# A change to a kernel

A Trainium2 kernel in raw Bass. Each change is traced through the code before it is run; then its result is given, and at the end why.

## The inputs

From the reference program:

~~~python
D_MODEL = 1024
BATCH = 1
SEQ = 256
DEPTH = 2
GRID_W = 64
NA_HEADS = 8
NA_HEAD_DIM = 64
NA_WIDTH = NA_HEADS * NA_HEAD_DIM
NA_WIN_R = 8
NA_WIN_C = 16
DA_HEADS = 4
DA_HEAD_DIM = 64
DA_V_DIM = 2 * DA_HEAD_DIM
DA_WIDTH = DA_HEADS * DA_V_DIM
MIX_WIDTH = NA_WIDTH + DA_WIDTH
IN_COLS = 4 * NA_WIDTH + 4 * DA_WIDTH
Q_BLOCK = 128
T5_BUCKETS = 32
T5_MAX_EXACT = 8
T5_MAX_DIST = 128
NORM_EPS = 1e-6
SUBLN_EPS = 1e-5
N_A_LAYERS = DEPTH // 2
N_B_LAYERS = DEPTH - N_A_LAYERS
POOL_WINDOWS = (2, 4, 8, 16)
N_POOL_GROUPS = len(POOL_WINDOWS)
POOL_GROUP = D_MODEL // N_POOL_GROUPS
HEAD_DIM = 128
N_HEADS = D_MODEL // HEAD_DIM
MOBA_BLOCK = 256
MOBA_TOPK = 3
Q_CHUNK = 64
D_FF = ((8 * D_MODEL // 3 + 255) // 256) * 256
ROPE_THETA = 10000.0
EPS = 1e-6
N_SUBLAYERS = 3
N_MOD = 3 * N_SUBLAYERS
MACARON_WEIGHT = 0.5
_drawn_inputs = setup_inputs
def setup_inputs(seed=0):
    out = dict(first_inputs(seed))
    for name, value in second_inputs(seed + 1).items():
        if name != "x":
            out[name + "_2"] = value
    return out
def setup_inputs(seed=0):
    import zlib
    import numpy as np
    out = dict(_drawn_inputs(seed))
    spreads = {}
    factors = {'norm_g': 5.13,
     'na_rpb': 4.675,
     'subln_g': 8.0,
     'final_g': 4.998,
     'kv_norm_2': 5.571,
     'k_norm_2': 8.0,
     'q_norm_2': 8.0}
    for name, (base, spread) in spreads.items():
        noise = np.random.default_rng([zlib.crc32(name.encode()), seed]).standard_normal(out[name].shape)
        drawn = base * np.exp(spread * noise) if base else spread * noise
        out[name] = __import__('jax').numpy.asarray(drawn.astype(out[name].dtype))
    for name, factor in factors.items():
        out[name] = (out[name] * factor).astype(out[name].dtype)
    return out
~~~

## The kernel

This version passes the check below. Parts that the changes do not touch are left out, as marked.

~~~python
import math
from contextlib import ExitStack
import numpy as np
import concourse.bass as bass
from concourse import mybir
ALU = mybir.AluOpType
ACT = mybir.ActivationFunctionType
AX = mybir.AxisListType
F32 = mybir.dt.float32
F32R = mybir.dt.float32r
P = 128
D = 1024
T = 256
NT = T // P
KC = D // P
DEPTH = 2
HEADS_NA, DH_NA = 8, 64
HEADS_DA, DV_DA = 4, 128
GRID_W, WIN_R, WIN_C = 64, 8, 16
GRID_R = T // GRID_W
QB = 64
DFF = 2816
GC = 256
NG = DFF // GC
NH, DH = 8, 128
UNIT = 2048
LOW_PIECE = 512
X_AWAY, X_BACK = 13, 25
RAW, RING = 6, 4
BIASES = 2
EPS, SUB_EPS = 1e-6, 1e-5
NEG = -1e30
N_VEC = 20
FOLDS = ((0, 1), (2, 3, 4, 5), (6, 7), (8, 9, 10), (11, 12, 13), (14, 15, 16), (17, 18), (19,))
QUAD = 32
QUIET = (("pool", ("up", 0, 1)), ("kv", ("up", 1, 0)))
ADA_RING = 4
ACT_T = {8: 0, 10: 1, **{4 * g + 2: g - 1 for g in range(3, NG)}}
K_MEAN, K_T = {7: 0, 12: 1}, {19: 0, 23: 1}
ROW_STORES = {("up", 0, 0): {28: ("down", 0, 0), 32: "pool_scale", 36: "pool_shift", 40: "pool"},
              ("up", 0, 1): {40: ("down", 0, 1)}, ("up", 1, 0): {40: ("down", 1, 0), 42: "o"},
              ("up", 1, 1): {40: ("down", 1, 1)}}
WARM_UP = (3, 1)
SUM_STEPS = (5, 7, 9, 11, 12, 14, 15, 18, 22, 31)
POOL_IN = (0, 5, 7, 9, 10, 11, 12, 13, 14, 15)
POOL_UP = (0, *range(5, 2 * NG, 2))
POOL_UP_FIRST = {(0, 0): (1,), (0, 1): (1, 2)}
POOL_KV = (0,)
POOL_OUT = (0, 1)
POOL_Q = (0,)
POOL_O = (0, 1, 2)
POOL_DOWN = (1, 3, 5, 7)
JOB_BANKS = (4, 5, 6)
ADA_BANK = 7
W_IN_ORDER = (2048, 2560, 3072, 0, 512, 1024, 3584, 1536)
IN_GROUPS = (("q", "b"), ("k", "b"), ("v", "b"), ("q", "a"), ("k", "a"), ("v", "a"), ("g", "b"), ("g", "a"))
class Signals:
    def __init__(self, ctx, nc, known):
        self.ctx, self.nc, self.known = ctx, nc, known
        self.sems, self.count, self.seen = {}, {}, {}
    def sem(self, kind):
        if kind not in self.sems:
            self.sems[kind] = self.ctx.enter_context(self.nc.semaphore(kind))
        return self.sems[kind]
    def inc(self, kind, *key):
        self.count[kind] = self.count.get(kind, 0) + 1
        assert (kind, key) not in self.seen, (kind, key)
        self.seen[kind, key] = self.count[kind]
        return self.sem(kind), 1
    def same(self, kind, key, other, other_key):
        self.seen[kind, key] = (other, self.seen[other, other_key])
    def at(self, kind, *key):
        assert not self.known or (kind, key) in self.known, (kind, key)
        value = self.known.get((kind, key), 1)
# ... lines 75 to 77 left out
class Banks:
    def __init__(self, known):
        self.known, self.given = known, {}
    def __getitem__(self, key):
        return self.known.get(key, 0)
    def __setitem__(self, key, bank):
        self.given[key] = bank
def weight_units(w_in, w_out, ffn_in, ffn_out, pool_w, w_kv, w_q, w_o):
# ... lines 86 to 97 left out
    def ffn(layer, i):
        column_groups(("up", layer, i), ffn_in[layer, i],
                      [((g * GC, (g + 1) * GC), (DFF + g * GC, DFF + (g + 1) * GC)) for g in range(NG)])
# ... lines 101 to 108 left out
    column_groups("kv", w_kv, [((c, c + 512),) for c in range(0, 2 * D, 512)])
    ffn(1, 0)
    column_groups("q", w_q[0], [((c, c + 512),) for c in range(0, D, 512)])
# ... lines 112 to 126 left out
def column_fill(s):
    if s < 8:
        return {4: 4, 6: 5}.get(s)
    return {0: 2 * (s // 4) + 2, 1: 2 * (s // 4) + 3}.get(s % 4)
def program(nc, known, x_in, w_in, w_out, ffn_in, ffn_out, pool_w, w_kv, w_q, w_o, ada_w, kv_ada_w,
# ... lines 132 to 135 left out
    vec_src = ([(ada_w[0], i * D) for i in range(9)] + [(kv_ada_w, 0), (kv_ada_w, D)]
               + [(ada_w[1], i * D) for i in range(9)])
# ... lines 138 to 143 left out
    for name in (("down", 0, 0), ("down", 0, 1)):
        load[first[name]:first[name] + NG - 4] = 1.5
# ... lines 146 to 157 left out
    for n, vecs in enumerate(FOLDS):
        e = half_end(vecs[-1], 1)
        if e < first["up", 0, 0]:
            layer = int(e >= first["in", 1])
            s = min(s for s in SUM_STEPS if s >= fill_step(e - first["in", layer]) + 2 + (e - first["in", layer] == 8) and (layer, s) not in taken)
            taken.add((layer, s))
            sum_step[layer, s] = [n]
            continue
        for a, b, wait in ((*QUIET[0], 3), (*QUIET[1], 1), (("up", 0, 0), ("up", 0, 0), 5)):
            if first[a] - 4 <= e < first[b] + wait:
                e = first[b] + wait + (wait > 1 and first[b] + wait in sum_unit.values())
        sum_unit[n] = e
    def up_sum(e):
        for layer in range(DEPTH):
            for i in range(2):
                k = e - first["up", layer, i]
                if 0 <= k < 2 * NG:
                    return ("up", layer, i), 4 + k if k < 4 else 4 * (k // 2) + 2 + k % 2
        return None
    vec_end = [sum_unit.get(n, 0) + 4 for n, vecs in enumerate(FOLDS) for _ in vecs]
    with ExitStack() as ctx:
        S = Signals(ctx, nc, known.get("signals", {}))
        job_bank, acc_bank = Banks(known.get("jobs", {})), Banks(known.get("accs", {}))
        def sb(name, shape, dt=F32, where=None):
            return (where or ctx).enter_context(nc.sbuf_tensor(name, shape, dt))
        with ExitStack() as in_place:
            raw = sb("raw", [P, RAW, UNIT], where=in_place)
        w_lo = sb("w_lo", [P, RAW, UNIT], F32R)
        w_hi = sb("w_hi", [P, RING, UNIT], F32R)
        ada_raw = sb("ada_raw", [P, ADA_RING, 2, 512])
        ada_acc = sb("ada_acc", [P, 512])
        parts = sb("parts", [P, 2, 4, D // QUAD])
        fold = sb("fold", [P, P])
        x = sb("x", [P, NT, D])
        hn = sb("hn", [P, NT, D])
        h_hi = sb("h_hi", [P, KC, T], F32R)
        h_lo = sb("h_lo", [P, KC, T], F32R)
        row = sb("row", [P, D])
        ident = sb("ident", [P, P])
        gcols = sb("gcols", [P, 10, KC])
        bcols = sb("bcols", [P, N_VEC, KC])
        mods = sb("mods", [P, N_VEC, KC])
        mod_lines = sb("mod_lines", [KC, 2, P])
        ccol = sb("ccol", [P, 3, KC])
        poolc = sb("poolc", [P, KC])
        lamr = sb("lamr", [P, DEPTH, 4, DH_NA])
        stat = sb("stat", [P, 64])
        minus_half = sb("minus_half", [P, 2 * NH])
        qk_norm = sb("qk_norm", [P, 2, DH])
        trig = sb("trig", [P, NT, 2, DH // 2])
        trig_w = sb("trig_w", [P, 2, NT, 4, DH // 2])
        pool_gate = trig_w.rearrange("p w t i d -> p (w t i d)")
        qk_stage = hn[:, :, 0:512]
        ffn_tanh = hn[:, 0, 0:512].rearrange("p (t c) -> p t c", t=NT)
        ffn_gate = hn[:, 0, 512:1024].rearrange("p (t c) -> p t c", t=NT)
        ffn_act = hn[:, 1, :].rearrange("p (r t c) -> p r t c", r=2, t=NT)
        with ExitStack() as one:
            qT = {b: sb(f"q{b}T", [P, 4, T], where=one) for b in "ab"}
            kT = {b: sb(f"k{b}T", [P, 4, T], where=one) for b in "ab"}
            vv = {b: sb(f"v{b}", [P, NT, 512], where=one) for b in "ab"}
            gg = {b: sb(f"g{b}", [P, NT, 512], where=one) for b in "ab"}
            lg1 = sb("lg1", [P, 2, NT, T], where=one)
            pr1 = sb("pr1", [P, 4, NT, T], where=one)
            pT1 = sb("pT1", [P, 2, NT, T], where=one)
            bias1 = sb("bias1", [P, BIASES, NT, T], where=one)
            yn_hi = sb("yn_hi", [P, 4, T], F32R, one)
            yn_lo = sb("yn_lo", [P, 4, T], F32R, one)
            subc = sb("subc", [P, DEPTH, KC], where=one)
            lamt = sb("lamt", [P, DEPTH, 8], where=one)
        with ExitStack() as early:
            pool_rows = sb("pool_rows", [P, 2, D], where=early)
            bands = sb("bands", [P, 4, 3, P], where=early)
        kvT = sb("kvT", [P, NH, T])
        kvv = sb("kvv", [P, NT, D])
        with ExitStack() as two:
            a_hi = sb("a_hi", [P, DFF // P, T], F32R, two)
            a_lo = sb("a_lo", [P, DFF // P, T], F32R, two)
        with ExitStack() as three:
            x_hat01 = sb("x_hat01", [P, NT, D], where=three)
        with ExitStack() as four:
            q2T = sb("q2T", [P, NH, T], where=four)
            qk = sb("qk", [P, NT, D], where=four)
            rot = sb("rot", [P, NT, D], where=four)
# ... lines 241 to 252 left out
        mod_rows = nc.dram_tensor("mod_rows", (len(ROWS), D), F32, kind="Internal").ap()
# ... lines 254 to 263 left out
        first_consts = [(ident[:], identity), (gcols[:], norm_cols)]
# ... lines 265 to 268 left out
        x_rows = nc.dram_tensor("x_rows", (T, D), F32, kind="Internal").ap()
# ... lines 270 to 279 left out
        def bank(b, n=1):
            return ps[:, b:b + n, :].rearrange("p b c -> p (b c)")
# ... lines 282 to 287 left out
        for layer in range(DEPTH):
            pool_units |= {first["in", layer] + k for k in POOL_IN}
            pool_units |= {first["out", layer] + k for k in POOL_OUT}
            for i in range(2):
                pool_units |= {first["up", layer, i] + k for k in (*POOL_UP, *POOL_UP_FIRST.get((layer, i), ()))}
# ... lines 293 to 306 left out
        def short_work(layer, s):
            work = [("ada_reduce", n) for n in sum_step.get((layer, s - 1), [])]
# ... lines 309 to 318 left out
            work += [("ada", n) for n in sum_step.get((layer, s), [])]
# ... lines 320 to 335 left out
        def norm_cols_of(name):
            col, vecs = NORMS[name]
            if vecs is None:
# ... lines 339 to 343 left out
        def _(sp):
            sp.dma_start(x[:, 0, :], x_in[0:P, :]).then_inc(x_in_sem[0], 16)
            for u in range(NU):
# ... lines 347 to 349 left out
                into = raw[:, u % RAW, :].rearrange("p (k n) -> p k n", k=parts[0].shape[1])
                at = 0
                if u == 0:
                    for k in range(0, 4, 2):
                        sp.dma_start(into[:, k:k + 2, :], parts[0][:, k:k + 2, :]).then_inc(
                            raw_in[0] if k else half_in, 16)
                for part in parts if u else ():
                    n = part.shape[2]
                    sp.dma_start(into[:, :, at:at + n], part).then_inc(raw_in[u % RAW], 16)
# ... lines 359 to 361 left out
                if u == 3:
                    for to, src in consts:
                        sp.dma_start(to, src).then_inc(const_in, 16)
# ... lines 365 to 385 left out
        def _(pool):
# ... lines 387 to 409 left out
            def link(ins):
                n = S.count.get("pool_chain", 0)
                ins.then_inc(*S.inc("pool_chain", n))
                pool.wait_ge(S.sem("pool_chain"), n + 1)
            def rope_keys(g):
                pool.wait_ge(*S.at("kv_copied", g))
                pool.wait_ge(*S.at("trig_ready"))
                for t in range(NT):
                    src = qk[:, t, g * 512:(g + 1) * 512].rearrange("p (h d) -> p h d", d=DH)
# ... lines 419 to 422 left out
                    x1, x2, o1, o2 = src[:, :, 0:half], src[:, :, half:DH], dst[:, :, 0:half], dst[:, :, half:DH]
# ... lines 424 to 437 left out
            def low_parts(name, upto=None):
                u0 = first[name]
                n = {"in": 16, "up": 2 * NG, "down": NG, "k": 8, "q": 4, "o": 4}[name[0]]
                for u in range(u0, u0 + n if upto is None else u0 + upto + 1):
# ... lines 442 to 505 left out
        def _(act):
# ... lines 507 to 516 left out
            def norm_stat(name, t, squares=hn):
# ... lines 518 to 520 left out
            def norm_scale(name, t, into=hn):
                act.wait_ge(*S.at("rsqrt_ready", name, t))
                act.wait_ge(*S.at("squares_ready", name, t))
                act.activation(into[:, t, :], x[:, t, :], ACT.Copy, scale=st(t)).then_inc(
# ... lines 525 to 531 left out
            def stage_second(name, t, scale, shift, part, kind="xT_done"):
# ... lines 533 to 535 left out
                for k in (2 * part, 2 * part + 1):
                    kk = 4 + k
                    block_ = bank(b)[:, k * P:(k + 1) * P]
                    ins = act.activation(block_, block_, ACT.Identity, scale=scale[:, kk:kk + 1],
                                         bias=shift[:, kk:kk + 1] if shift is not None else 0.0)
# ... lines 541 to 552 left out
            def norm(name, last, front=norm_front):
# ... lines 554 to 561 left out
                if shift is not None:
# ... lines 563 to 570 left out
            def copy_pT(into, b, width, *key):
                act.wait_ge(*S.at("pT_done", *key))
                act.activation(into, bank(b)[:, 0:width], ACT.Copy).then_inc(*S.inc("pT_ready", *key))
# ... lines 574 to 583 left out
            def row_load(name, into=row):
                act.wait_ge(row_out[name], 16)
                act.dma_start(into[:], row_of[name].broadcast_to([P, D])).then_inc(row_in[name], 16)
# ... lines 587 to 591 left out
            def load_bias(i):
# ... lines 593 to 595 left out
                into, src = (near_bias(i), na_bias[layer, h]) if kind == "na" else (bias1[:, i % BIASES], t5_bias[h])
                act.dma_start(into, src).then_inc(bias_in[i % BIASES], 16)
            for into, src in first_consts:
                act.dma_start(into, src).then_inc(first_in, 16)
# ... lines 600 to 612 left out
            def encoder_work(layer, s):
                for what, i in short_work(layer, s):
# ... lines 615 to 622 left out
                    elif what == "da_out":
# ... lines 624 to 627 left out
                        act.activation(hn[:, :, 512 + i * P:512 + (i + 1) * P],
# ... lines 629 to 648 left out
            def first_norm():
# ... lines 650 to 667 left out
                for t in range(NT):
                    act.wait_ge(x_in_sem[t], 16)
                    act.activation(hn[:, t, :], x[:, t, :], ACT.Square, accum_out=st(t)).then_inc(
# ... lines 671 to 673 left out
            for layer in range(DEPTH):
# ... lines 675 to 686 left out
                for s in range(32):
                    for g in range(8):
                        if s == group_end(g):
# ... lines 690 to 694 left out
                            def evacuate(into, fn=ACT.Copy, at=0, scale=1.0):
                                if layer:
                                    return act.activation(into, ps[:, b:b + 2, :], fn, scale=scale)
                                for t in range(NT):
                                    ins = act.activation(into[:, t, :], bank(b + t), fn, scale=st(at + t))
# ... lines 700 to 713 left out
                if layer == DEPTH - 1:
                    act.dma_start(row[:], final_row.broadcast_to([P, D])).then_inc(row_in["final"], 16)
# ... lines 716 to 722 left out
            def final_front(name, t):
                def stat():
                    final_stat(name, t)
                def scaled():
                    act.wait_ge(*S.at("x_ready", "f00", t))
                    act.wait_ge(*S.at("rsqrt_ready", "f00", t))
                    act.activation(hn[:, t, :], hn[:, t, :], ACT.Copy, scale=st(2 + t)).then_inc(
# ... lines 730 to 733 left out
            def final_stat(name, t):
                act.wait_ge(*S.at("x_ready", "fin", t))
                if t:
                    act.wait_ge(*S.at("squares_ready", "f00", 0))
                act.activation(squares_of_x, x[:, t, :], ACT.Square, accum_out=st(t)).then_inc(
                    *S.inc("squares_ready", "fin", t))
                act.wait_ge(*S.at("xg_ready", t))
                act.activation(squares_of_xg, hn[:, t, :], ACT.Square, accum_out=st(2 + t)).then_inc(
                    *S.inc("squares_ready", name, t))
            def copy_kT(s):
                if s in K_T:
                    g = K_T[s]
                    for pair in range(2):
                        act.wait_ge(*S.at("kT_done", g, pair))
                        b = job_bank["kT", g, pair]
                        h0 = 4 * g + 2 * pair
                        act.activation(kvT[:, h0:h0 + 2, :].rearrange("p h c -> p (h c)"), bank(b), ACT.Copy).then_inc(
                            *S.inc("kT_ready", g, pair))
            def ffn(layer, i):
                name = ("up", layer, i)
                u0 = first[name]
                def high_act(g):
                    act.wait_ge(*S.at("actT_done", name, g))
                    b = job_bank["actT", name, g]
                    act.activation(a_hi[:, 2 * g:2 * g + 2, :].rearrange("p k c -> p (k c)"), bank(b),
                                   ACT.Copy).then_inc(*S.inc("a_hi_ready", name, g))
                for s in range(4 * NG):
                    for g in range(NG):
                        if s == group_end(g):
                            act.wait_ge(*S.at("acc_done", name, g, 1))
                            if g:
                                act.wait_ge(*S.at("act_ready", name, g - 1))
                            b = acc_bank[(*name, g)]
                            act.activation(ffn_tanh, ps[:, b:b + 2, 0:GC], ACT.Tanh, scale=0.5).then_inc(
                                *S.inc("tanh_ready", name, g))
                    if s in ACT_T:
                        high_act(ACT_T[s])
                    if name == ("up", 0, 0) and s == X_AWAY:
                        for t in range(NT):
                            act.wait_ge(*S.at("x_ready", "f00", t))
                            act.dma_start(x_rows[t * P:(t + 1) * P, :], x[:, t, :]).then_inc(x_away, 16)
                    if name == ("up", 0, 0) and s == X_BACK:
                        act.wait_ge(x_away, 16 * NT)
                        for r in range(GRID_R):
                            act.dma_start(grid_row(r), x_rows.rearrange("(c r) d -> r c d", r=GRID_R)[r]).then_inc(
                                x_back, 16)
                    if name == ("up", 1, 0):
                        copy_kT(s + 16)
                    if s in ROW_STORES[name]:
                        row_store(ROW_STORES[name][s])
                    if name == ("up", 0, 0) and s in (38, 42):
                        row_load(ROW_STORES[name][s - 6], pool_rows[:, (s - 38) // 4, :])
                    if column_fill(s):
                        fill(u0 + column_fill(s))
                d = first["down", layer, i]
                fill(d + 2)
                high_act(NG - 1)
                fill(d + 4)
                row_load(("down", layer, i))
                if name == ("up", 0, 0):
                    row_load("pool", pool_gate)
                fill(d + NG - 1)
            norm("f00", first["up", 0, 0] - 1, final_front)
            act.dma_start(bands[:], window_weights).then_inc(late_in, 16)
            ffn(0, 0)
            u = first["pool"]
            def pooled_high_half(t, half):
                b = job_bank["mix", t, half]
                act.wait_ge(*S.at("mix_done", t, half))
                act.activation(h_hi[:, 4 * half:4 * half + 4, t * P:(t + 1) * P],
                               bank(b).rearrange("p (k c) -> p k c", k=4), ACT.Copy).then_inc(
                    *S.inc("pooled_hi_ready", t, half))
# ... lines 806 to 827 left out
            for s in range(16):
# ... lines 829 to 834 left out
                for g in [g for g in range(4) if group_end(g) == s]:
                    act.wait_ge(*S.at("acc_done", "kv", g, 1))
                    b = acc_bank["kv", g]
                    into = (qk if g < 2 else kvv)[:, :, (g % 2) * 512:(g % 2) * 512 + 512]
                    act.activation(into, ps[:, b:b + 2, :], ACT.Copy).then_inc(*S.inc("kv_copied", g))
# ... lines 840 to 856 left out
            def q_square(t, c):
                act.wait_ge(*S.at("acc_done", "q", c, t))
                act.activation(hn[:, t, c * 512:c * 512 + 512], bank(acc_bank["q", c] + t), ACT.Square).then_inc(
# ... lines 860 to 921 left out
        def _(dve):
            done, low_done, sums_done = [0], [0], [0]
            def link(ins):
                n = S.count.get("dve_chain", 0)
                ins.then_inc(*S.inc("dve_chain", n))
                dve.wait_ge(S.sem("dve_chain"), n + 1)
            def fold_columns():
                every = ident.rearrange("p (q r) -> p r q", r=QUAD)
# ... lines 930 to 942 left out
            def reduce_vectors(n):
# ... lines 944 to 947 left out
                sums = bank(b)[:, 0:len(vecs) * D // QUAD].rearrange("p (v k q) -> p q v k", k=KC, q=P // QUAD)
# ... lines 949 to 975 left out
            def ada(j):
# ... lines 977 to 979 left out
                for i in range(2):
                    k = 2 * pair + i
                    src, c = ada_raw[:, j % ADA_RING, i, :], ccol[:, 2, k:k + 1]
                    if k == 0:
                        link(dve.tensor_scalar(acc, src, c, None, ALU.mult))
                        continue
                    into = ada_acc[:] if k == KC - 1 else acc
                    ins = dve.scalar_tensor_tensor(out=into, in0=src, scalar=c, in1=acc, op0=ALU.mult, op1=ALU.add)
# ... lines 988 to 1012 left out
            def sums(upto):
                while sums_done[0] <= min(upto, NU - 1):
                    u = sums_done[0]
                    for n, e in sum_unit.items():
                        if e + 4 == u and up_sum(e) is None:
# ... lines 1018 to 1027 left out
            def norm_mean(name, t):
                dve.wait_ge(*S.at("squares_ready", name, t))
                dve.tensor_scalar(st(t), st(t), 1.0 / D, EPS, ALU.mult, ALU.add).then_inc(
                    *S.inc("mean_ready", name, t))
            def stage_first(name, t, scale, shift, kind="xT_done"):
# ... lines 1033 to 1038 left out
                if shift is not None:
# ... lines 1040 to 1051 left out
            def norm(name, last, update, begun=False):
                scale, shift = norm_cols_of(name)
                vecs = NORMS[name][1]
                assert vecs is None or vec_end[max(vecs)] <= last, (name, vec_end[max(vecs)], last)
# ... lines 1056 to 1075 left out
            def add_update(src, name, gate, gate_row=row):
                def update(t):
                    dve.wait_ge(*S.at("acc_done", src, t))
                    b = acc_bank[src, t]
# ... lines 1080 to 1085 left out
            def first_norm():
                scale, _ = norm_cols_of("a0")
                def first_low(t, half):
                    tok, b = slice(t * P, (t + 1) * P), job_bank["xT_done", "a0", t, half]
                    dve.wait_ge(*S.at("h_hi_ready", "a0", t, half))
                    for k in range(4):
                        kk = 4 * half + k
                        ins = dve.scalar_tensor_tensor(
                            out=h_lo[:, kk, tok], in0=bank(b)[:, k * P:(k + 1) * P], scalar=scale[:, kk:kk + 1],
                            in1=h_hi[:, kk, tok].bitcast(F32), op0=ALU.mult, op1=ALU.subtract)
# ... lines 1096 to 1110 left out
                dve.tensor_scalar(st(0, NT), st(0, NT), 1.0 / D, EPS, ALU.mult, ALU.add).then_inc(
# ... lines 1112 to 1157 left out
            def gate_na(layer):
                dve.wait_ge(*S.at("y_ready", "na", layer, NA_PAIRS - 1))
                dve.wait_ge(*S.at("gate_ready", layer, "a"))
                y = hn[:, :, 0:512]
# ... lines 1162 to 1168 left out
            def gate_da(layer):
# ... lines 1170 to 1176 left out
                for t in range(NT):
                    for h in range(HEADS_DA):
                        y = hn[:, t, 512 + h * P:512 + (h + 1) * P]
# ... lines 1180 to 1183 left out
            def encoder_work(layer, s):
                for what, h in short_work(layer, s):
                    if what == "ada_reduce":
                        reduce_vectors(h)
                    elif what == "qkT":
                        q_or_k, kind = IN_GROUPS[h]
                        into = (qT if q_or_k == "q" else kT)[kind]
                        for pair in range(2):
                            dve.wait_ge(*S.at("qkT_done", layer, h, pair))
                            b = job_bank["qkT", layer, h, pair]
                            ins = dve.tensor_scalar(into[:, 2 * pair:2 * pair + 2, :].rearrange("p k c -> p (k c)"),
# ... lines 1195 to 1232 left out
                    elif what == "na_out":
# ... lines 1234 to 1238 left out
                        pair = hn[:, :, h * 2 * DH_NA:(h + 1) * 2 * DH_NA].rearrange("p t (j d) -> p t j d", j=2)
# ... lines 1240 to 1251 left out
            for layer in range(DEPTH):
# ... lines 1253 to 1283 left out
                for n in sum_step.get((layer, 31), []):
# ... lines 1285 to 1287 left out
            def final_update(t):
# ... lines 1289 to 1291 left out
                dve.tensor_tensor(hn[:, t, :], x[:, t, :], row[:], ALU.mult).then_inc(*S.inc("xg_ready", t))
                dve.wait_ge(*S.at("squares_ready", "fin", t))
                link(dve.tensor_scalar(st(8 + t), st(t), EPS / D, EPS * EPS, ALU.mult, ALU.add))
                norm_mean("fin", t)
                if t:
                    lows(first["up", 0, 0] + 2)
                dve.wait_ge(*S.at("squares_ready", "f00", t))
                dve.scalar_tensor_tensor(out=st(2 + t), in0=st(2 + t), scalar=1.0 / D, in1=st(8 + t), op0=ALU.mult,
                                         op1=ALU.add).then_inc(*S.inc("mean_ready", "f00", t))
                dve.wait_ge(*S.at("rsqrt_ready", "fin", t))
                dve.tensor_scalar(x[:, t, :], hn[:, t, :], st(t), None, ALU.mult).then_inc(*S.inc("x_ready", "f00", t))
            def ffn(layer, i):
                name = ("up", layer, i)
                u0 = first[name]
                def low_act(g):
                    dve.wait_ge(*S.at("a_hi_ready", name, g))
                    b = job_bank["actT", name, g]
                    sl = (slice(None), slice(2 * g, 2 * g + 2), slice(None))
                    dve.tensor_tensor(a_lo[sl].rearrange("p k c -> p (k c)"), bank(b),
                                      a_hi[sl].rearrange("p k c -> p (k c)").bitcast(F32),
                                      ALU.subtract).then_inc(*S.inc("a_lo_ready", name, g))
                def gate(g):
                    dve.wait_ge(*S.at("tanh_ready", name, g))
                    b = acc_bank[(*name, g)]
                    link(dve.scalar_tensor_tensor(out=ffn_gate, in0=ffn_tanh, scalar=1.0, in1=ps[:, b:b + 2, 0:GC],
                                                  op0=ALU.add, op1=ALU.mult))
                    if g >= 2:
                        dve.wait_ge(*S.at("actT_done", name, g - 2))
                    dve.tensor_tensor(ffn_act[:, g % 2], ps[:, b:b + 2, GC:2 * GC], ffn_gate, ALU.mult).then_inc(
                        *S.inc("act_ready", name, g))
                    dve.wait_ge(*S.at("act_ready", name, g))
                def reduce_sums(s):
                    for n, e in sum_unit.items():
                        if up_sum(e) == (name, s):
                            reduce_vectors(n)
                for s in range(4 * NG):
                    for g in range(NG):
                        if s == group_end(g):
                            gate(g)
                    if s in ACT_T:
                        low_act(ACT_T[s])
                    reduce_sums(s - 1)
                    if column_fill(s):
                        lows(u0 + column_fill(s))
                    if s == 5:
                        sums(u0 + 2)
                    if s == 7 or s >= 9 and s % 4 == 1:
                        sums(u0 + column_fill(max(s, 9)) - 2 * (s == 7))
                reduce_sums(4 * NG - 1)
                d = first["down", layer, i]
                fill(d + 2)
                low_act(NG - 1)
                fill(d + NG - 1)
            norm("f00", first["up", 0, 0] - 1, final_update)
            ffn(0, 0)
            dve.wait_ge(x_back, 16 * GRID_R)
            update = add_update(("down", 0, 0), "pool", ("down", 0, 0))
            assert vec_end[4] <= first["down", 0, 0] + 6 and vec_end[7] <= first["pool"] - 1
            u = first["pool"]
            def gate01(t):
                dve.wait_ge(*S.at("acc_done", ("pool",), t))
                both = bank(acc_bank[("pool",), t], 2)
                dve.wait_ge(row_in["pool"], 16)
                dve.tensor_tensor(both, both, pool_gate, ALU.mult).then_inc(*S.inc("gated01", t))
            def add01(t):
                dve.wait_ge(*S.at("gated01", t))
                dve.tensor_tensor(x[:, t, :], bank(acc_bank[("pool",), t], 2), x[:, t, :], ALU.add).then_inc(
                    *S.inc("x_ready", "f01", t))
            def modulate_half(t, half):
                dve.wait_ge(*S.at("rsqrt_ready", "pool", t))
                c = slice(512 * half, 512 * half + 512)
                if t == 0:
                    dve.wait_ge(row_in["pool_scale"], 16)
                    dve.wait_ge(row_in["pool_shift"], 16)
                link(dve.scalar_tensor_tensor(out=hn[:, t, c], in0=x[:, t, c], scalar=st(t), in1=pool_rows[:, 0, c],
                                              op0=ALU.mult, op1=ALU.mult))
                dve.tensor_tensor(hn[:, t, c], hn[:, t, c], pool_rows[:, 1, c], ALU.add).then_inc(
# ... lines 1369 to 1406 left out
            def rope_views(t, c):
                src = bank(acc_bank["q", c] + t).rearrange("p (h d) -> p h d", d=DH)
# ... lines 1409 to 1412 left out
                return src[:, :, 0:half], src[:, :, half:DH], dst[:, :, 0:half], dst[:, :, half:DH], factors, crosses
# ... lines 1414 to 1431 left out
            def query_mean(t, c):
                at = 48 + 8 * t + 4 * c
                dve.wait_ge(*S.at("q_squared", t, c))
                dve.tensor_reduce(st(at, 4), hn[:, t, c * 512:c * 512 + 512].rearrange("p (h d) -> p h d", d=DH),
# ... lines 1436 to 1485 left out
            def mb_out(t, c):
# ... lines 1487 to 1491 left out
                dve.tensor_tensor(hn[:, t, c * 512:c * 512 + 512].rearrange("p (h d) -> p h d", h=4),
# ... lines 1493 to 1548 left out
        def _(pe):
# ... lines 1550 to 1609 left out
            def fold_sums(n):
# ... lines 1611 to 1614 left out
                pe.matmul(bank(b)[:, 0:len(vecs) * D // QUAD], fold[:], parts[:, n % 2, 0:len(vecs), :], start=True,
# ... lines 1616 to 1632 left out
                              between=lambda: between(s), lo_ready=ready("lo", t, i) if g == 0 else ())
                    if t == 1:
                        ada_jobs(u0 + 2 * g + i)
                    after(s)
            def row_pair_half(name, n, i, t, lhs, b, k_in_lhs=None, between=lambda: None, lo_ready=()):
                u0 = first[name if name in first else name[0]]
                half_step(u0 + i, t, 2, 2 * i if k_in_lhs is None else k_in_lhs, lhs, [b[t], b[t] + 1], i == 0,
                          i == n - 1, done=(name, t) if i == n - 1 else None, between=between, lo_ready=lo_ready)
                if t == 1:
                    ada_jobs(u0 + i)
            def row_pair_product(name, n, lhs, ready, freed, after=lambda n: None, next_norm=None):
                b = {}
                windows = [[0, 1]] + [[i] for i in range(2, n - RING)] if n > RING else []
                windows += [list(range(n - RING, n))]
                steps = [(i, t) for w in windows for t in range(NT) for i in w]
                for n_step, (i, t) in enumerate(steps):
                    if t not in b:
                        b[t] = acc_use((name, t), freed(t))
                    lhs_wait(ready(i, t))
                    row_pair_half(name, n, i, t, lhs, b)
                    if n_step == len(steps) - 2 and next_norm:
                        if next_norm == "pool":
                            mix(0)
                        else:
                            norm_T(next_norm, 0)
                    after(n_step)
            def h_ready(name):
                return lambda part, t, half: [(f"h_{part}_ready", name, t, half)]
            def transpose_half(name, t, half, event, waits=()):
                lhs_wait(waits)
                b = job(event, (name, t, half), ("h_lo_ready", name, t, half))
                src = {"f01": x_hat01, "a0": x}.get(name, hn)
                for k in range(4):
                    kk = 4 * half + k
                    ins = pe.transpose(bank(b)[:, k * P:(k + 1) * P], src[:, t, kk * P:(kk + 1) * P], ident[:])
                ins.then_inc(*S.inc(event, name, t, half))
            def norm_T(name, t, hat=None):
                if name == "a0":
                    pe.wait_ge(x_in_sem[t], 16)
                for half in range(2):
                    transpose_half(name, t, half, "xT_done", [("x_hat_ready", hat or name, t)] if name != "a0" else ())
            def mix_part(half, to, of):
                b = job_bank["mix", to, half]
                for k in range(4):
                    kk = 4 * half + k
                    ins = pe.matmul(bank(b)[:, k * P:(k + 1) * P], hn[:, of, kk * P:(kk + 1) * P],
                                    bands[:, kk // 2, PAIRS.index((to, of)), :],
                                    start=(of == 0 and (to == 0 or k == 0)),
                                    stop=(of == to and (to == 0 or k == 3)))
                if of == to:
                    ins.then_inc(*S.inc("mix_done", to, half))
            def mix(t):
                pe.wait_ge(late_in, 16)
                for half in range(2):
                    pe.wait_ge(*S.at("modulated", t, half))
                    if t == 0:
                        job("mix", (0, half), ("pooled_lo_ready", 0, half))
                    mix_part(half, t, t)
            def mix_across():
                for half in range(2):
                    job("mix", (1, half), ("pooled_lo_ready", 1, half))
                    mix_part(half, 1, 0)
            def encoder_work(layer, s):
                for what, h in short_work(layer, s):
                    if what == "ada":
                        fold_sums(h)
                    elif what == "qkT":
                        pe.wait_ge(*S.at("qk_staged", layer, h))
                        for pair in range(2):
                            b = job("qkT", (layer, h, pair), ("qkT_half" if pair == 0 else "qkT_ready", layer, h))
                            for c in range(2):
                                for t in range(NT):
                                    col = (2 * pair + c) * P
                                    ins = pe.transpose(bank(b)[:, c * T + t * P:c * T + (t + 1) * P],
                                                       qk_stage[:, t, col:col + P], ident[:])
# ... lines 1708 to 1736 left out
                    elif what == "da_pT":
# ... lines 1738 to 1740 left out
                        for t in range(NT):
                            for c in range(NT):
                                ins = pe.transpose(bank(b)[:, c * T + t * P:c * T + (t + 1) * P],
                                                   pr1[:, w, t, c * P:(c + 1) * P], ident[:])
                        ins.then_inc(*S.inc("pT_done", *key))
                    elif what == "na_pT":
                        key = ("na", layer, h)
                        b = job("pT", key, ("pT_ready", *key))
                        for j in range(2):
                            pe.wait_ge(*S.at("exp_ready", "na", layer, 2 * h + j))
                            for t in range(NT):
                                ins = pe.transpose(bank(b)[:, j * T + t * P:j * T + (t + 1) * P],
                                                   pr1[:, (2 * h + j) % 4, t, 0:P], ident[:])
# ... lines 1754 to 1821 left out
            def keys_T(s):
                if s in K_T:
                    g = K_T[s]
                    for t in range(NT):
                        pe.wait_ge(*S.at("roped", "k", g, t))
                    for pair in range(2):
                        b = job("kT", (g, pair), ("kT_ready", g, pair))
                        for c in range(2):
                            for t in range(NT):
                                col = g * 512 + (2 * pair + c) * P
                                ins = pe.transpose(bank(b)[:, c * T + t * P:c * T + (t + 1) * P],
                                                   rot[:, t, col:col + P], ident[:])
                        ins.then_inc(*S.inc("kT_done", g, pair))
            def ffn(layer, i, norm_name, gate_vec, after_name):
                name, down = ("up", layer, i), ("down", layer, i)
                def actT(g):
                    pe.wait_ge(*S.at("act_ready", name, g))
                    b = job("actT", (name, g), ("a_lo_ready", name, g))
                    for t in range(NT):
                        for c in range(2):
                            into = bank(b)[:, c * T + t * P:c * T + (t + 1) * P]
                            if name == ("up", 0, 0):
                                n = P // GRID_R
                                by_row = bank(b)[:, c * T:(c + 1) * T].rearrange("p (r q) -> p q r", r=GRID_R)
                                into = by_row[:, t * n:(t + 1) * n, :]
                            ins = pe.transpose(into, ffn_act[:, g % 2, t, c * P:(c + 1) * P], ident[:])
                    ins.then_inc(*S.inc("actT_done", name, g))
                def turn_row(row_name):
                    pe.wait_ge(*S.at("mod_ready", ROWS[row_name]))
                    b = job("row", (row_name,), ("row_copied", row_name))
                    pe.transpose(bank(b)[0:KC, 0:P], mods[:, ROWS[row_name], :], ident[:]).then_inc(
                        *S.inc("row_turned", row_name))
                def after_up(s):
                    if s in ROW_STORES[name]:
                        turn_row(ROW_STORES[name][s])
                    if s == 2 and norm_name != "f10":
                        norm_T(norm_name, 1)
                    if s in ACT_T:
                        actT(ACT_T[s])
                    if norm_name == "f10":
                        keys_T(s + 16)
                def after_down(n):
                    if n == 1:
                        actT(NG - 1)
                column_product(name, NG, h_ready(norm_name), lambda g: ("act_ready", name, g), after_up)
                row_pair_product(down, NG, (a_hi, a_lo), lambda i, t: [("a_lo_ready", name, i)],
                                 lambda t: ("x_ready", after_name, t), after_down,
                                 after_name if after_name != "end" else None)
            ffn(0, 0, "f00", 2, "pool")
            u = first["pool"]
            wh = w_hi[:, u % RING, :].rearrange("p (g k n) -> p g k n", g=4, k=2)
            wl = w_lo[:, u % RAW, :].rearrange("p (g k n) -> p g k n", g=4, k=2)
            def pool_product(t, b, groups):
                tok = slice(t * P, (t + 1) * P)
                lhs_wait([("w_hi_ready", u), ("w_lo_ready", u)])
                for g in groups:
                    lhs_wait([("pooled_hi_ready", t, g // 2), ("pooled_lo_ready", t, g // 2)])
                    o_ = ps[:, b + g // 2, (g % 2) * 256:(g % 2) * 256 + 256]
                    for k in range(2):
                        pe.matmul(o_, h_hi[:, 2 * g + k, tok], wh[:, g, k, :], start=(k == 0), stop=False)
                        pe.matmul(o_, h_lo[:, 2 * g + k, tok], wh[:, g, k, :], start=False, stop=False)
                        ins = pe.matmul(o_, h_hi[:, 2 * g + k, tok], wl[:, g, k, :], start=False, stop=(k == 1))
                if groups[-1] == 3:
                    ins.then_inc(*S.inc("acc_done", ("pool",), t))
            pool_product(0, acc_use((("pool",), 0), ("x_ready", "f01", 0)), (0, 1, 2, 3))
            mix_across()
            mix(1)
            b = acc_use((("pool",), 1), ("x_ready", "f01", 1))
            norm_T("f01", 0)
            pool_product(1, b, (0, 1, 2, 3))
            S.same("unit_used", (u,), "acc_done", (("pool",), NT - 1))
            ffn(0, 1, "f01", 8, "kv")
            def after_kv(s):
# ... lines 1895 to 1901 left out
            def queries_T(t, c):
                pe.wait_ge(*S.at("roped", "q", t, c))
                b = job("q2T", (t, c), ("q2T_ready", t, c))
                for k, h in enumerate(mb_heads(c)):
                    ins = pe.transpose(bank(b)[:, k * P:(k + 1) * P], rot[:, t, h * P:(h + 1) * P], ident[:])
# ... lines 1907 to 1917 left out
            def mb_pT(t, c):
                for j in range(t + 1):
                    pe.wait_ge(*S.at("exp_ready", "mb", t, c, j if t else 1))
                    b = job("pT", ("mb", t, c, j), ("pT_ready", "mb", t, c, j))
                    for i in range(4):
                        at = j * 512 + i * P
                        ins = pe.transpose(bank(b)[:, i * P:(i + 1) * P], pr2[:, c, at:at + P], ident[:])
# ... lines 1925 to 2016 left out
def kernel(**inputs):
    import concourse.bacc as bacc
    from concourse.bass_utils import run_bass_kernel_spmd
    def get(name):
        return np.ascontiguousarray(np.asarray(inputs[name]))
# ... lines 2022 to 2030 left out
    ada_b = get("ada_b_2").reshape(DEPTH, 9, D)
    inv = (10000.0 ** (-np.arange(0, DH, 2, dtype=np.float64) / DH)).astype(f32)
    angle = (np.arange(T, dtype=f32)[:, None] * inv[None, :]).astype(np.float64)
    lam = np.stack([get(f"lambda_{n}") for n in ("q1", "k1", "q2", "k2")], axis=1)
    arrays = {
        "x_in": get("x").reshape(T, D)[order],
        "w_in": get("w_in"), "w_out": get("w_out"), "ffn_in": get("ffn_w_in_2"), "ffn_out": get("ffn_w_out_2"),
        "pool_w": get("pool_w_2"), "w_kv": get("w_kv_2"), "w_q": get("w_q_2"), "w_o": get("w_o_2"),
        "ada_w": get("ada_w_2"), "kv_ada_w": get("kv_ada_w_2"),
        "norm_cols": cols(np.concatenate([get("norm_g"), get("final_g")[None], get("norm_g_2").reshape(6, D),
                                          get("kv_norm_2")[None]])),
        "ada_b_cols": cols(np.concatenate([ada_b[0], get("kv_ada_b_2").reshape(2, D), ada_b[1]])),
        "c_cols": cols(get("c_2")[0]),
        "na_bias": tiles(np.where(inside[near], get("na_rpb")[:, :, dr[near], dc[near]], f32(NEG)).astype(f32)),
        "t5_bias": tiles(np.moveaxis(get("t5_table")[t5_index()[order[:, None], order[None, :]]], -1, 0)),
        "lam_rows": np.broadcast_to(lam, (P, *lam.shape)),
        "sub_cols": np.concatenate([np.ones((P, DEPTH, 4), f32),
                                    np.broadcast_to(get("subln_g").T[:, :, None], (P, DEPTH, 4))], axis=2),
        "qk_rows": np.broadcast_to(np.stack([get("q_norm_2")[0], get("k_norm_2")]), (P, 2, DH)),
        "pool_cols": cols(get("pool_scale_2")[0]),
# ... lines 2051 to 2055 left out
        "identity": np.eye(P, dtype=f32), "final_row": get("final_g").reshape(1, D),
    }
    arrays = {name: np.ascontiguousarray(a) for name, a in arrays.items()}
    def build(known):
# ... lines 2060 to 2062 left out
        out = nc.dram_tensor("out", (T, D), F32, kind="ExternalOutput").ap()
# ... lines 2064 to 2067 left out
    return np.asarray(result.results[0]["out"]).reshape(1, T, D)
~~~

## The check

Each version is built for the chip and then run in the instruction-level simulator with its race detector on. The run must end, and the outputs must be finite and agree with the reference within bounds. A version can fail by a data race, a semaphore race, a deadlock, NaN or inf, wrong values, a read of memory that it has not written, or a refusal by the build. The simulator fills memory that was never written with NaN and refuses most reads of bytes that still belong to an earlier tile.

## Change 1, to the kernel above

~~~diff
--- before.py
+++ after.py
@@ -189,10 +189,14 @@
         parts = sb("parts", [P, 2, 4, D // QUAD])
         fold = sb("fold", [P, P])
         x = sb("x", [P, NT, D])
+        with ExitStack() as in_place:
+            hn_r = sb("hn_r", [P, NT, D], F32R, in_place)
         hn = sb("hn", [P, NT, D])
         h_hi = sb("h_hi", [P, KC, T], F32R)
         h_lo = sb("h_lo", [P, KC, T], F32R)
         row = sb("row", [P, D])
+        with ExitStack() as in_place:
+            ident_r = sb("ident_r", [P, P], F32R, in_place)
         ident = sb("ident", [P, P])
         gcols = sb("gcols", [P, 10, KC])
         bcols = sb("bcols", [P, N_VEC, KC])
@@ -1664,7 +1668,11 @@
                 src = {"f01": x_hat01, "a0": x}.get(name, hn)
                 for k in range(4):
                     kk = 4 * half + k
-                    ins = pe.transpose(bank(b)[:, k * P:(k + 1) * P], src[:, t, kk * P:(kk + 1) * P], ident[:])
+                    into = bank(b)[:, k * P:(k + 1) * P]
+                    if src is hn:
+                        ins = pe.transpose(into.bitcast(F32R), hn_r[:, t, kk * P:(kk + 1) * P], ident_r[:])
+                    else:
+                        ins = pe.transpose(into, src[:, t, kk * P:(kk + 1) * P], ident[:])
                 ins.then_inc(*S.inc(event, name, t, half))
             def norm_T(name, t, hat=None):
                 if name == "a0":
~~~

### Trace

1. The hunks, in order.
 - Hunk 1a: allocates `hn_r`, `[P, NT, D]` F32R, inside a stack that closes before `hn` is allocated.
 - Hunk 1b: does the same with `ident_r`, `[P, P]` F32R, before `ident`.
 - Hunk 2: in `transpose_half`, when `src is hn`, the PE transpose reads `hn_r` and `ident_r` and writes the PSUM block as F32R. Otherwise it is as before. No semaphore, bank or index changes.

2. Does `hn_r` lie on the bytes of `hn`? `hn_r` takes 2*1024*4 = 8192 bytes per partition. Its `with` closes and the space returns, and the next allocation is `hn`, also 8192 bytes. Nothing is allocated between, so both start where `x` ends. The `row` tensor comes later. The kernel already has this form: `raw` is opened in `in_place`, closed, and `w_lo` of the same shape follows. That code needs both names on one place, as its stack name says. Net growth is zero.

3. Does `ident_r` lie on `ident`? It takes 128*4 = 512 bytes, opened after `row` and closed directly before `ident`, also 512 bytes. `row` stays allocated, so it cannot slip between them. Same base, same size.

4. Which calls take the new branch? `src = {"f01": x_hat01, "a0": x}.get(name, hn)`. For "a0" it is `x`, for "f01" `x_hat01`, and both keep the plain path. Names such as "f00" and "f10" return the object `hn`, so `src is hn` holds. `hn` is bound once in the printed code, and `qk_stage`, `ffn_tanh` and `ffn_act` are separate views.

5. Indices: for half 0, k=0, kk=0, columns 0:128 go to bank columns 0:128. A middle trip, half 0, k=3, has kk=3, columns 384:512. The last, half 1, k=3, has kk=7, columns 896:1024, into bank columns 384:512. For t=1 the offset is 1024 elements in both names. Each output is 128 four-byte columns, and four blocks fill exactly one 2 KiB bank.

6. Who writes these bytes before the first read? No instruction writes under `hn_r` or `ident_r`. The bytes come from writes under `hn`, such as `act.activation(into[:, t, :], x[:, t, :], ACT.Copy, scale=st(t))` with `into=hn` and the one in `final_front`, and, for `ident`, from the DMA in `first_consts`. In `norm_T` the read waits on `("x_hat_ready", hat or name, t)` through `lhs_wait`. This covers the same bytes by address, so NaN-filled memory is not met. The first F32R use is after "a0", whose fp32 transposes already needed `ident`. A name-based view of initialised memory would object, but the check's terms are bytes. The passing code uses `raw` and `w_lo` alternately on one address, which shows only that aliases in use together can pass. This remains a risk.

7. Are later overwrites of `hn` still ordered? The final transpose still carries `ins.then_inc(*S.inc(event, name, t, half))`. `ins` is set in both branches, so one increment is made per half. Matmuls complete in program order by the Trainium skill (TensorE), so the last one stands for all four. No wait went with the old line. The bank is still requested by `job(...)` with the same release event.

8. Are the operands legal? Both inputs are F32R in SBUF, and the output is F32R in PSUM. The PSUM page says transposes write the input dtype uncast, so bitcasting the output matches that rule. Four-byte elements avoid the pairing trouble of narrow transposes. The page also says float32r matmuls force col_grp 0xf; M is 128 here, so all four quadrants are written anyway. Whether a builder demands that an F32R operand come from a rounding writer, the Trainium skill does not say.

9. Could precision fall? `h_hi` and `h_lo` are derived from the PSUM block, and `first_low` subtracts `h_hi` from the scaled block. Rounding before that split would be lost to both parts. Does a float32r transpose round? An ordinary F32R product would be suspect, but transpose mode moves values and writes them uncast. The stored `hn` bytes are full fp32 and are not rounded by the alias, so the bits should arrive whole. The consumer reads `bank(b)` as F32, the same four bytes. On that reading the values are identical.

10. PSUM state: `has_written` may be touched, yet transposes accumulate nothing here. The later `ps` groups open with `start` where printed. No new engine touches a bank.

11. Weighing: addresses, order and shapes close. The riskiest access is the PE read of `hn_r`, written only as `hn`. It is closed by the stack that ends just before `hn = sb("hn", ...)` and by the `x_hat_ready` wait. What stays open is a builder rule on F32R producers, then rounding in the transpose. The forecast is a pass with moderate confidence.

Verdict before the run: it passes the check (chance of passing: 66 in 100).

### Result

The version read memory that it had not written, or went out of bounds.

~~~text
RuntimeError: Attempt to read data for sbuf tensor ident_r (id: 19) accessed memory that's potentially conflicting with
  - ident (line 182, 
~~~

## Why change 1 failed

Another version passed the same check. Against the failing version (the hunks that bear on the fault; 4 others are left out):

~~~diff
--- before.py
+++ after.py
@@ -189,14 +189,10 @@
         parts = sb("parts", [P, 2, 4, D // QUAD])
         fold = sb("fold", [P, P])
         x = sb("x", [P, NT, D])
-        with ExitStack() as in_place:
-            hn_r = sb("hn_r", [P, NT, D], F32R, in_place)
         hn = sb("hn", [P, NT, D])
         h_hi = sb("h_hi", [P, KC, T], F32R)
         h_lo = sb("h_lo", [P, KC, T], F32R)
         row = sb("row", [P, D])
-        with ExitStack() as in_place:
-            ident_r = sb("ident_r", [P, P], F32R, in_place)
         ident = sb("ident", [P, P])
         gcols = sb("gcols", [P, 10, KC])
         bcols = sb("bcols", [P, N_VEC, KC])
@@ -1668,11 +1664,7 @@
                 src = {"f01": x_hat01, "a0": x}.get(name, hn)
                 for k in range(4):
                     kk = 4 * half + k
-                    into = bank(b)[:, k * P:(k + 1) * P]
-                    if src is hn:
-                        ins = pe.transpose(into.bitcast(F32R), hn_r[:, t, kk * P:(kk + 1) * P], ident_r[:])
-                    else:
-                        ins = pe.transpose(into, src[:, t, kk * P:(kk + 1) * P], ident[:])
+                    ins = pe.transpose(bank(b)[:, k * P:(k + 1) * P], src[:, t, kk * P:(kk + 1) * P], ident[:])
                 ins.then_inc(*S.inc(event, name, t, half))
             def norm_T(name, t, hat=None):
                 if name == "a0":
~~~

`ident_r` and `ident` are each `[P, P]` of 4-byte elements, 512 bytes per partition. The stack holding `ident_r` closes just before `ident` is allocated, so they share a place.

The only printed fill is `first_consts = [(ident[:], identity), ...]`, which writes under `ident`. No printed line writes `ident_r`. The changed `pe.transpose(into.bitcast(F32R), hn_r[...], ident_r[:])` then reads those bytes under `ident_r`, and the simulator refuses. The message names the pair: `ident_r`, "potentially conflicting with" `ident`.

The deciding rule comes from the check's text and the message: most reads of bytes that still belong to another tile are refused, and this read of `ident_r` was. That ownership follows the name of the last write is likely, not stated. The bytes of `hn_r` are likewise written only as `hn`; whether its read would be refused, the run does not show.

The first printed hunk of the repair drops both aliases, and the second restores reads of `hn` and `ident`. This satisfies the name rule by withdrawing the F32R transpose.

On a chip the same addresses would hold the bytes written, and the old waits remain, so this refusal alone marks no harm. The PSUM page says transposes write the input dtype uncast, but gives no measurement for float32r. The F32R transpose itself was not run.

The trace in hindsight. Step 6 went wrong. It wrote "No instruction writes under `hn_r` or `ident_r`", which for `ident_r` is the fault, then discounted it with "the check's terms are bytes", though it added that a risk remains. The check's terms are also whose bytes they are: it refuses most reads of bytes "that still belong to an earlier tile". Step 11 then left this risk out of what stays open: it called the read of `hn_r` closed by the stack and the `x_hat_ready` wait, which settle address and order but not ownership, and it did not weigh `ident_r`.

Step 6 rightly drew little from the precedent of `raw` and `w_lo`, but did not look at its writers. `sp.dma_start(into...)` fills `raw` under the name `raw`, so that alias has a writer of its own. `ident_r` has none, and the printed `first_consts` shows it.

Step 9 expected bit-exact float32r transposes and step 11 kept rounding open, which was right: the PSUM page supports an uncast write in general, without a float32r measurement. The passing version has no such transpose in `transpose_half`.

To carry over. When a change reads a buffer through a second allocation laid on the same bytes, find whether the last write of those bytes before each read was under that second name; this simulator's ownership check refuses most reads where it was not, and equal addresses and correct waits do not lift such a refusal.
